# A change to a kernel

A Trainium2 kernel in raw Bass. Each change is traced through the code before it is run; then its result is given, and at the end why.

## The inputs

From the reference program:

~~~python
D_MODEL = 1024
BATCH = 1
SEQ = 1024
DEPTH = 1
N_META = 16
GRID_W = 64
BRANCH_W = D_MODEL // 2
D_MIX = 3 * BRANCH_W
NORM_EPS = 1e-6
NA_HD = 64
NA_HEADS = BRANCH_W // NA_HD
WIN_R = 8
WIN_C = 16
GLA_HEADS = 4
GLA_DV = BRANCH_W // GLA_HEADS
GLA_DK = GLA_DV // 2
GLA_KW = GLA_HEADS * GLA_DK
GLA_LR = 16
GLA_NORMALIZER = 16.0
GLA_CHUNK = 64
GLA_NORM_EPS = 1e-5
RW_N = 64
RW_HEADS = BRANCH_W // RW_N
RW_W_LORA = 64
RW_A_LORA = 64
RW_V_LORA = 32
RW_GN_EPS = 64e-5
CONV_W = 3
NA_COLS = 4 * BRANCH_W
GLA_COLS = 2 * GLA_KW + 2 * BRANCH_W + 2 * GLA_LR
RW_SHIFT_COLS = 3 * BRANCH_W + 2 * RW_W_LORA + 2 * RW_A_LORA
RW_COLS = RW_SHIFT_COLS + BRANCH_W
P_IN = NA_COLS + GLA_COLS + RW_COLS
_first_inputs = first_inputs
_narrow_inputs = first_inputs
DEPTH_2 = 2
N_MIXERS = 2
HEAD_DIM = 64
N_Q_HEADS = D_MODEL // HEAD_DIM
N_KV_HEADS = N_Q_HEADS // 4
GQA_GROUP = N_Q_HEADS // N_KV_HEADS
WINDOW = 128
BLOCK = 128
ROT_DIM = HEAD_DIM // 4
ROPE_THETA = 500000.0
def setup_inputs(seed=0):
    out = dict(first_inputs(seed))
    for name, value in second_inputs(seed + 1).items():
        if name != "x":
            out[name + "_2"] = value
    return out
def setup_inputs(seed=0):
    import zlib
    import numpy as np
    out = dict(_drawn_inputs(seed))
    spreads = {}
    factors = {'attn_sink_2': 64.0, 'lru_b_rgate_2': 55.421, 'lru_b_igate_2': 33.595}
    for name, (base, spread) in spreads.items():
        noise = np.random.default_rng([zlib.crc32(name.encode()), seed]).standard_normal(out[name].shape)
        drawn = base * np.exp(spread * noise) if base else spread * noise
        out[name] = __import__('jax').numpy.asarray(drawn.astype(out[name].dtype))
    for name, factor in factors.items():
        out[name] = (out[name] * factor).astype(out[name].dtype)
    return out
~~~

## The kernel

This version passes the check below. Parts that the changes do not touch are left out, as marked.

~~~python
from contextlib import ExitStack, contextmanager
import numpy as np
import concourse.bass as bass
from concourse import mybir
F32 = mybir.dt.float32
I32 = mybir.dt.int32
U32 = mybir.dt.uint32
ALU = mybir.AluOpType
ACT = mybir.ActivationFunctionType
AX = mybir.AxisListType
P = 128
D = 1024
# ... lines 13 to 18 left out
COLS = X0 + SEQ
NT = SEQ // P
# ... lines 21 to 34 left out
DECAY = float(np.exp(-0.5))
ALPHA = 4 ** 0.25
LN_EPS = 1e-5
NE, FF, CAP = 16, 1024, 128
HALF_FF = FF // 2
SLABS = 24
# ... lines 41 to 43 left out
        self.sem, self.n = sem, 0
    def up(self, by=1):
        self.n += by
        return self.sem, by
    def now(self):
        return self.sem, self.n
# ... lines 50 to 67 left out
    def sem(self, name):
        t = Tally(self.ctx.enter_context(self.nc.semaphore(f"{name}_{self.number}")))
        self.tallies.append(t)
        return t
# ... lines 72 to 74 left out
        for first in [n for n in numbers if n - 1 not in numbers]:
# ... lines 76 to 89 left out
        st = Stage(k, sb, ctx)
        yield st
        st.restart()
def constants(k, sb):
    gp, done = k.nc.gpsimd, k.constants_done
    c = {name: sb(name, [P, P], F32) for name in ("ident", "ones", "before", "after", "upto", "from")}
    c.update((name, sb(name, [P, CH], F32)) for name in ("upto64", "from64"))
# ... lines 97 to 101 left out
    def keep_where(ap, cols, base, col, part):
        gp.wait_ge(*done.now())
        gp.affine_select(out=ap, in_=ap, compare_op=ALU.is_ge, fill=0.0, base=base, pattern=[[col, cols]],
                         channel_multiplier=part).then_inc(*done.up())
    for name, conds in (("ident", [(0, 1, -1), (0, -1, 1)]), ("ones", []), ("before", [(-1, 1, -1)]),
# ... lines 107 to 112 left out
    k.first = [sb(f"first_block{i}", [P, KD, P], F32) for i in range(2)]
# ... lines 114 to 133 left out
    k.idle_source = c["ones"]
# ... lines 135 to 139 left out
def block_one_norm(k, c, ps, io, hnT, sb):
    nc = k.nc
    with stage(k, sb) as st:
# ... lines 143 to 148 left out
        g_in, zeroed, eps_set = st.sem("norm_g_in"), st.sem("hnT_zeroed"), st.sem("eps_set")
# ... lines 150 to 154 left out
        bank = lambda i, half: ps[2 * (i % 3) + half]
# ... lines 156 to 168 left out
        def gpsimd(gp):
            gp.memset(hnT[:, :, 0:M0], 0.0).then_inc(*zeroed.up())
        def scalar(ac):
            ac.preload_act_table_set("natural_log_exp_and_others")
            for i in range(n):
# ... lines 174 to 180 left out
                ac.activation(stat[i][0:r, 0:1], stat[i][0:r, 0:1], ACT.Ln, bias=eps[0:r, :],
                              scale=1.0 / D).then_inc(*logged.up())
                ac.wait_ge(*logged.now())
                ac.activation(stat[i][0:r, 1:2], stat[i][0:r, 0:1], ACT.Exp, scale=-0.5).then_inc(*rooted.up())
# ... lines 185 to 223 left out
def project(pe, ps, w, src, spans, banks, out_rows=P):
# ... lines 225 to 239 left out
def attention_branch(k, c, ps, io, hnT, mix, sb):
    nc = k.nc
    with stage(k, sb) as st:
# ... lines 243 to 289 left out
        for b, (kind, p) in enumerate(blocks):
            at[kind, p] = (b, sum(len(span_of[x]) for x, _ in blocks[:b]))
        turns_before = lambda s: 5 * sum(s > at[K, p][1] for p in range(NP))
        kind_of = [kind for kind, _ in blocks for _ in span_of[kind]]
        def taken(s):
            by_vector = kind_of[s] == G
            return (gated if by_vector else copied).sem, sum((x == G) == by_vector for x in kind_of[:s + 1])
# ... lines 297 to 316 left out
        def setup_gpsimd(gp):
            def select(ap, base, part, h, r, q):
                gp.wait_ge(*mask_built.now())
                gp.affine_select(out=ap, in_=ap, compare_op=ALU.is_ge, fill=NEG, base=base,
# ... lines 321 to 365 left out
        def images_ready(p, rb):
            done = [2 * (3 * len(ROWS[x]) + (x in (1, 2))) for x in range(4)]
            return p * sum(done) + sum(done[:rb + 1])
# ... lines 369 to 628 left out
        def vector(ve):
            scale = CH ** -0.5
# ... lines 631 to 634 left out
            ve.tensor_scalar(b2, b2, 1.0 / scale, None, ALU.mult).then_inc(*biased.up())
# ... lines 636 to 638 left out
            for t in range(steps + 3):
# ... lines 640 to 651 left out
                if t < steps:
# ... lines 653 to 656 left out
                    for i in (2 * t, 2 * t + 1):
                        x, w = KIND[item(i)[2]], LONG[rb] * WIDE
                        ve.tensor_tensor_reduce(
                            s_sb[i % 6][:, 0:w], bank(i)[:, 0:w], image[i % 2][rb][:, x, :, :].rearrange("p r c -> p (r c)"),
                            scale, lowest[:, 0:1], ALU.add, ALU.max, stat[u][:, 0, i % 2:i % 2 + 1]).then_inc(*chain.up())
# ... lines 662 to 675 left out
def keep_masks(st, gp, done):
    keep = st.sb("keep", [P, 2, COLS])
    gp.memset(keep[:, :, :], 1.0).then_inc(*done.up())
    gp.wait_ge(*done.now())
    for d, at in ((0, 0), (1, CH - 1)):
        gp.memset(keep[:, d, :].rearrange("p (c t) -> p c t", t=CH)[:, :, at:at + 1], 0.0).then_inc(*done.up())
    return keep
def chunk_sums(ve, out, x, keep, d):
    if d == 0:
        return [ve.tensor_tensor_scan(out[:, :], keep[:, 0, :], x[:, :], 0.0, ALU.mult, ALU.add)]
    back = slice(COLS - 1, X0 - 1, -1)
    return [ve.tensor_tensor_scan(out[:, 0:X0], keep[:, 0, 0:X0], x[:, 0:X0], 0.0, ALU.mult, ALU.add),
            ve.tensor_tensor_scan(out[:, back], keep[:, 1, back], x[:, back], 0.0, ALU.mult, ALU.add)]
# ... lines 689 to 696 left out
def gla_branch(k, c, ps, io, hnT, mix, sb):
    nc = k.nc
    with stage(k, sb) as st:
        PAIRS, GROUPS = 2, NC // RB
# ... lines 701 to 703 left out
        gd, up = st.sb("gla_gd", [48, COLS]), st.sb("gla_up", [48, 2 * P])
# ... lines 705 to 711 left out
        S = [st.sb(f"gla_state{d}", [P, NC + 2, P]) for d in range(2)]
# ... lines 713 to 724 left out
        keep = keep_masks(st, nc.gpsimd, g)
# ... lines 726 to 730 left out
        units += [("sum", 0, j, h) for j in range(2) for h in range(2)]
        units += [("gate", p, j, h) for p in range(2) for h in range(2) for j in range(2)]
        units += [("sum", 1, j, h) for j in range(2) for h in range(2)]
# ... lines 734 to 740 left out
        def claim(pe, *name):
            u = number[name]
            before = sum(reads(units[x]) for x in range(u % 3, u, 3))
# ... lines 744 to 749 left out
        def emptied_by(*name):
            u = number[name]
            return emptied[u % 3].sem, sum(reads(units[x]) for x in range(u % 3, u + 1, 3))
# ... lines 753 to 800 left out
        def gpsimd(gp):
# ... lines 802 to 804 left out
            for h in HALF:
                for d, sign in ((0, 1), (1, -1)):
                    gp.wait_ge(*g.now())
                    gp.affine_select(out=mask[h, d, :], in_=mask[h, d, :], compare_op=ALU.is_ge, fill=0.0, base=0,
# ... lines 809 to 902 left out
        def sum_tensor(pe, p):
            for j in range(2):
                for h in range(2):
                    claim(pe, "sum", p, j, h)
                    pe.wait_ge(squared.sem, 4 * p + 2 * j + h + 1)
                    pe.matmul(bank("sum", p, j, h)[:, :], c["ones"][:, :],
# ... lines 909 to 977 left out
        def grow_scalar(ac, p, d):
            ac.wait_ge(summed.sem, 3 * p + 1 + 2 * d)
            ends, out = by_chunk(cum[d][:, :]), dec[p][d]
            if d == 0:
                ac.activation(out[:, :], ends[:, :, CH - 1], ACT.Exp, scale=1.0 / 16).then_inc(*ended.up())
            else:
                ac.activation(out[:, 0:1], ends[:, 0:1, CH - 1], ACT.Exp, scale=1.0 / 16).then_inc(*ended.up())
                ac.activation(out[:, 1:], ends[:, 1:, 0], ACT.Exp, scale=1.0 / 16).then_inc(*ended.up())
            ac.activation(lw[d][:, :], cum[d][:, :], ACT.Exp, scale=-1.0 / 16).then_inc(*grown.up())
            ac.wait_ge(*ended.now())
            ac.activation(cum[d][:, :], cum[d][:, :], ACT.Exp, scale=1.0 / 16).then_inc(*grown.up())
# ... lines 989 to 1001 left out
        def root_scalar(ac, p):
            for j in range(2):
                for h in range(2):
                    s = slice(512 * j, 512 * j + 512)
                    ready(ac, "sum", p, j, h)
                    ac.activation(tmp[h][:, s], bank("sum", p, j, h)[:, :], ACT.Ln, bias=eps[:, 0:1],
                                  scale=1.0 / P).then_inc(*done("sum", p, j, h))
                    ac.wait_ge(*emptied_by("sum", p, j, h))
                    ac.activation(tmp[h][:, s], tmp[h][:, s], ACT.Exp, scale=-0.5).then_inc(*rooted.up())
# ... lines 1011 to 1069 left out
        def sums_vector(ve, p, d):
# ... lines 1071 to 1075 left out
            for ins in chunk_sums(ve, cum[d], lw[d], keep, d):
# ... lines 1077 to 1193 left out
def rwkv_branch(k, c, ps, io, hnT, mix, sb):
    nc = k.nc
    with stage(k, sb) as st:
        PAIRS, GROUPS, FULL = 4, 5, 4
# ... lines 1198 to 1201 left out
        SLOTS = NC + 1 + FULL
# ... lines 1203 to 1212 left out
        S, eps = st.sb("rw_state", [P, 2, CH]), st.sb("rw_eps", [P, 1])
# ... lines 1214 to 1293 left out
        keep = keep_masks(st, nc.gpsimd, g)
# ... lines 1295 to 1300 left out
        def setup_gpsimd(gp):
            def select(ap, n, base, col, part):
                gp.wait_ge(*g.now())
                gp.affine_select(out=ap, in_=ap, compare_op=ALU.is_ge, fill=0.0, base=base, pattern=[[col, n]],
# ... lines 1305 to 1708 left out
        def out_tensor(pe, first, last):
            for u in range(first, last):
# ... lines 1711 to 1847 left out
        def copy_raw(ac, raw, bank, first, counted):
            for j, (col, n) in enumerate(SPANS):
                ac.wait_ge(projected.sem, first + j + 1)
                ac.activation(raw[:, 1 + col:1 + col + n], bank[j][:, 0:n], ACT.Copy).then_inc(*counted.up())
# ... lines 1852 to 1868 left out
        def grow_scalar(ac, p, d):
            excl, csum = temps(p)[0][2 * d:2 * d + 2]
            ac.wait_ge(summed.sem, 3 * p + 1 + 2 * d)
            ac.activation(KB[d][:, :, slot_k(d)], by_chunk(csum), ACT.Exp, scale=DECAY).then_inc(*grown.up())
            ends, out = by_chunk(csum), dec[p % 2][d]
            if d == 0:
                ac.activation(out[:, :], ends[:, :, CH - 1], ACT.Exp, scale=-DECAY).then_inc(*ended.up())
            else:
                ac.activation(out[:, 0:1], ends[:, 0:1, CH - 1], ACT.Exp, scale=-DECAY).then_inc(*ended.up())
                ac.activation(out[:, 1:], ends[:, 1:, 0], ACT.Exp, scale=-DECAY).then_inc(*ended.up())
        def alpha_scalar(ac, p, d):
            excl, col = temps(p)[0][2 * d], slice(p, p + 1)
            ac.wait_ge(excluded.sem, 2 * p + d + 1)
            ac.activation(AR[d][:, :, sa], by_chunk(excl), ACT.Exp, scale=-DECAY).then_inc(*first_grown.up())
# ... lines 1883 to 1885 left out
            ac.activation(by_chunk(excl), KB[d][:, :, slot_b(d)], ACT.Identity, bias=vec["one_k_a"][:, col],
                          scale=vec["k_a"][:, col]).then_inc(*alpha_k.up())
# ... lines 1888 to 1920 left out
        def norm_root_scalar(ac, p):
            for i in range(2):
                t = norm_tmp(p, i)
                ac.wait_ge(n_var.sem, 2 * p + i + 1)
                ac.activation(t, ps[6 + i][:, :], ACT.Ln, bias=eps[:, 0:1], scale=1.0 / CH).then_inc(*n_root.up())
                ac.wait_ge(*n_root.now())
                ac.activation(t, t, ACT.Exp, scale=-0.5).then_inc(*n_root.up())
# ... lines 1928 to 1930 left out
        def between_scalar(ac, p):
# ... lines 1932 to 1954 left out
            if new:
# ... lines 1956 to 1959 left out
                ac.activation(kk[:, s0], kx[:, s0], ACT.Square, scale=vec["k_k"][:, p:p + 1]).then_inc(*squared.up())
                if old:
                    ac.wait_ge(qp_ready.sem, 2 * G + 2)
                for d in range(2):
                    ac.activation(AR[d][:, :, sr], by_chunk(temps(p)[0][2 * d + 1]), ACT.Exp, scale=-DECAY).then_inc(*grown.up())
# ... lines 1965 to 1969 left out
                ac.activation(nrm[:, s0], nrm[:, s0], ACT.Exp, scale=-0.5).then_inc(*rooted.up())
# ... lines 1971 to 2026 left out
        def sums_vector(ve, p, d):
# ... lines 2028 to 2030 left out
            for ins in chunk_sums(ve, csum, sig_, keep, d):
# ... lines 2032 to 2308 left out
def block_one_out(k, ps, io, mix, X, sb):
    nc = k.nc
    with stage(k, sb) as st:
        BLOCKS, HALF_K, PAIRS = 12, 6, 4
        wt, first = st.sb("out_w", [P, BLOCKS, D]), st.sb("out_first", [P, BLOCKS, 4 * P])
        third = st.sb("out_third", [P, BLOCKS, 2 * P])
        w_sum, x_sum = st.sb("out_w_sums", [P, 3, HALF_K, 512]), st.sb("out_in_sums", [P, 4, HALF_K, P])
        kept = [k.first[p // 2][:, :, :].rearrange("p k c -> p (k c)")[:, 512 * (p % 2):512 * (p % 2) + 512] for p in range(PAIRS)]
# ... lines 2317 to 2353 left out
        bank = lambda p, name: ps[BANK[p][name]]
        left, right = slice(0, 512), slice(512, 1024)
        ready = lambda b, h: (w_in[b][h].sem, 16)
        weight = lambda b, cols: wt[:, b, cols]
# ... lines 2358 to 2384 left out
        def tensor(pe):
            def raw(p, b):
                m = pe.matmul(bank(p, "12b21")[:, :], rows_of(p)[:, b, row_cols(p, 0)], weight(b, left), start=b == HALF_K,
# ... lines 2388 to 2408 left out
            for p in range(PAIRS):
                if p >= 2:
                    pe.wait_ge(*((third_in.sem, 32) if p == 2 else (fourth_in.sem, 16)))
                if p == 3:
                    product(p, "12b21", block(p, 0, 1), lambda j: weight(HALF_K + j, left))
# ... lines 2414 to 2417 left out
                product(p, "s4b22", x_sum[:, 3], lambda j: weight(HALF_K + j, right))
                pe.wait_ge(w_summed.sem, w_summed_at("t1_5"))
                product(p, "s1t1", x_sum[:, 0], lambda j: weight(j, right))
# ... lines 2421 to 2449 left out
        def vector(ve):
            def sum_weights():
                for j in range(HALF_K):
                    for h in range(2):
                        ve.wait_ge(*ready(j, h))
                    ve.tensor_tensor(weight(j, right), weight(j, right), weight(j, left), ALU.subtract).then_inc(*w_summed.up())
                for j in range(HALF_K):
                    ve.wait_ge(*ready(HALF_K + j, 1))
                    ve.wait_ge(w_summed.sem, w_summed_at(f"t1_{j}"))
                    ve.tensor_tensor(w_sum[:, 0, j, :], weight(HALF_K + j, right), weight(j, right),
                                     ALU.subtract).then_inc(*w_summed.up())
                for j in range(HALF_K):
                    ve.wait_ge(w_summed.sem, w_summed_at(f"t2_{j}"))
                    ve.tensor_tensor(w_sum[:, 1, j, :], w_sum[:, 0, j, :], weight(j, left), ALU.subtract).then_inc(*w_summed.up())
                for j in range(HALF_K):
                    ve.wait_ge(*ready(HALF_K + j, 0))
                    ve.tensor_tensor(w_sum[:, 2, j, :], w_sum[:, 0, j, :], weight(HALF_K + j, left),
# ... lines 2467 to 2469 left out
            def first_joins(p):
                h = h_rows[2 * p % 4][:, left]
                ve.wait_ge(h_in[2 * p % 4].sem, 16 * (p // 2 + 1))
                join(h, kept[p], h)
# ... lines 2474 to 2485 left out
            def later_joins(p):
                u, upper, lower = kept[p], h_rows[2 * p % 4], h_rows[(2 * p + 1) % 4]
# ... lines 2488 to 2517 left out
        def scalar(ac):
# ... lines 2519 to 2524 left out
            def root(t):
                s = stat[t]
                ac.wait_ge(totalled.sem, t + 1)
                ac.activation(s[:, 2:3], s[:, 2:3], ACT.Ln, bias=eps[:, :], scale=1.0 / D).then_inc(*logged.up())
                ac.wait_ge(*logged.now())
                ac.activation(s[:, 3:4], s[:, 2:3], ACT.Exp, scale=-0.5).then_inc(*rooted.up())
# ... lines 2531 to 2559 left out
def transpose_x(nc, c, ps, X, xT, st, x_in=None):
# ... lines 2561 to 2589 left out
def windowed_attention(k, c, ps, io, X, mix, sb):
    nc = k.nc
    with stage(k, sb) as st:
        HQ, HD, PAIRS = 16, 64, 8
# ... lines 2594 to 2612 left out
        w_sum, kept, u4 = st.sb("a_w_sums", [P, 4, 4, P]), st.sb("a_kept", [P, 512]), st.sb("a_u4", [P, 512])
# ... lines 2614 to 2639 left out
        bank = lambda p, name: ps[(made_at(p, name) - 1) % 4]
        first, second = slice(0, 512), slice(512, 1024)
# ... lines 2642 to 2660 left out
        def setup_gpsimd(gp):
# ... lines 2662 to 2664 left out
            for base, col, part in ((0, 1, -1), (2 * P, -1, 1)):
                gp.wait_ge(*g.now())
                gp.affine_select(out=mask[:, :], in_=mask[:, :], compare_op=ALU.is_ge, fill=NEG, base=base,
# ... lines 2668 to 2733 left out
        def block_product(pe, p, name, weights, x):
            back, join = FREED[name]
            if join is None:
# ... lines 2737 to 2792 left out
        def qkv_scalar(ac):
            for p in range(SEVENS):
# ... lines 2795 to 2797 left out
                ac.activation(kept[:, :], bank(p, "11")[:, :], ACT.Copy).then_inc(*copied.up())
# ... lines 2799 to 2840 left out
        def join(ve, out, a, b, op=ALU.add):
            ve.tensor_tensor(out, a, b, op).then_inc(*joined.up())
        def join_raw(ve, s, a, b, op=ALU.add):
# ... lines 2844 to 2847 left out
        def qkv_vector(ve):
            sum_inputs(ve)
            ve.wait_ge(small_in.sem, 64)
            for p in range(SEVENS):
# ... lines 2852 to 2856 left out
                join_raw(ve, s, bank(p, "12b21")[:, :], kept[:, :])
# ... lines 2858 to 2863 left out
                join(ve, kept[:, :], bank(p, "s2t2")[:, :], kept[:, :])
                ve.wait_ge(*joined_at(p, "u2"))
                join(ve, u4[:, :], bank(p, "s1t1")[:, :], kept[:, :])
# ... lines 2867 to 2871 left out
                join(ve, kept[:, :], bank(p, "s3t3")[:, :], kept[:, :])
# ... lines 2873 to 2876 left out
                join_raw(ve, s + 3, kept[:, :], bank(p, "22t4")[:, :], ALU.subtract)
# ... lines 2878 to 2932 left out
        def scalar(ac):
            ac.preload_act_table_set("natural_log_exp_and_others")
            ac.wait_ge(g.sem, g.n)
            for i in range(STEPS):
# ... lines 2937 to 2957 left out
                if t is not None:
# ... lines 2959 to 2964 left out
                    ac.activation(lst[:, 4:5], lst[:, 4:5], ACT.Ln, bias=lst[:, 7:8], scale=1.0 / D).then_inc(*l_chain.up())
                    ac.wait_ge(*l_chain.now())
                    ac.activation(lst[:, 5:6], lst[:, 4:5], ACT.Exp, scale=-0.5).then_inc(*rooted.up())
        def vector(ve):
            ve.wait_ge(g.sem, g.n)
            ve.wait_ge(rotated.sem, LATE)
            for i in range(STEPS):
# ... lines 2972 to 3006 left out
                if t is not None:
# ... lines 3008 to 3018 left out
                for h, half in enumerate((first, second)):
                    t = norm_step(i, 1 + h)
                    if t is not None and t < NT - 1:
# ... lines 3022 to 3026 left out
                for h, half in enumerate((first, second)):
                    t = norm_step(i, 3 + h)
                    if t is not None and t < NT - 1:
# ... lines 3030 to 3062 left out
def lru(k, c, ps, io, X, mix, sb):
    nc = k.nc
    with stage(k, sb) as st:
        BLK, N, PAIRS = 256, 4, 4
        xT, gT = st.sb("xT", [P, KD, SEQ]), st.sb("l_gT", [P, KD, SEQ])
        wb = k.first + [st.sb(f"w_block{i}", [P, KD, P]) for i in (2, 3)]
        w_sum, kept, u4 = st.sb("l_w_sums", [P, 4, 4, P]), st.sb("l_kept", [P, 512]), st.sb("l_u4", [P, 512])
# ... lines 3070 to 3087 left out
        kept_out = [sq[:, 0:512], sq[:, 512:1024], kept[:, :], flat_raw[:, 1536:2048]]
        w3 = w_blocks(io["lru_w_in_2"][0])
        small_in, zeroed, series, grown = st.sem("l_small_in"), st.sem("l_zeroed"), st.sem("l_series"), st.sem("l_series_exp")
# ... lines 3091 to 3095 left out
        scaled_in, decayed, tanhed, moved, united, rooted, first, scanned = (st.sem(n) for n in (
            "scaled_in", "decayed", "tanhed", "moved", "united", "rooted", "first", "scanned"))
# ... lines 3098 to 3116 left out
        bank = lambda use: ps[use % 8]
# ... lines 3118 to 3143 left out
        weight = lambda q, x, down: wb[(2 * q + x) % 4][:, 4 * down:4 * down + 4, :]
# ... lines 3145 to 3151 left out
        def setup_gpsimd(gp):
            gp.memset(raw[:, :, :], 0.0).then_inc(*zeroed.up())
            gp.wait_ge(*zeroed.now())
            gp.memset(eps[:, :], LN_EPS).then_inc(*zeroed.up())
        def setup_scalar(ac):
            ac.wait_ge(series.sem, 1)
            ac.activation(sm[0][:, :, :], sm[0][:, :, :], ACT.Exp).then_inc(*grown.up())
            ac.wait_ge(zeroed.sem, 2)
# ... lines 3160 to 3218 left out
        def tensor(pe):
# ... lines 3220 to 3227 left out
            def projection(q):
# ... lines 3229 to 3232 left out
                product(q, "11", weight(q, 0, 0), b11)
                product(q, "12b21", weight(q, 0, 1), b21)
# ... lines 3235 to 3244 left out
                product(q, "22t4", weight(q, 1, 1), x_part(3))
# ... lines 3246 to 3303 left out
        def scalar(ac):
            def keep(q):
                ac.wait_ge(made.sem, made_at(q, "11"))
                if q:
                    ac.wait_ge(joined.sem, joined_at(q - 1, "21"))
                ac.activation(kept[:, :], bank(use_of(q, "11"))[:, :], ACT.Copy).then_inc(*copied.up())
            def gelu_square(n):
                ac.wait_ge(convolved.sem, 8 * (n + 1))
                for x, last in enumerate(("12", "21")):
                    ac.wait_ge(joined.sem, joined_at(2 * n + 1, last))
                    ac.activation(raw[:, x, 2:2 + SEQ], gT[:, 2 * n + x, :], ACT.Square).then_inc(*gsq.up())
            def gelu_sigmoid(n):
                for x in range(2):
                    ac.wait_ge(gpoly.sem, 4 * n + 2 * x + 2)
                    ac.activation(raw[:, x, 2:2 + SEQ], raw[:, x, 2:2 + SEQ], ACT.Sigmoid,
                                  scale=2 * (2 / np.pi) ** 0.5).then_inc(*gsig.up())
# ... lines 3320 to 3330 left out
            def decay(n, u):
# ... lines 3332 to 3334 left out
                ac.activation(aa[u][:, :], rr[u][:, :], ACT.Exp, scale=rate).then_inc(*decayed.up())
                ac.activation(rr[u][:, :], rr[u][:, :], ACT.Tanh, scale=rate).then_inc(*tanhed.up())
# ... lines 3337 to 3340 left out
            def roots(n, us):
                for u in us:
                    ac.wait_ge(united.sem, 4 * n + u + 1)
                    ac.activation(rr[u][:, :], rr[u][:, :], ACT.Sqrt, scale=-1.0).then_inc(*rooted.up())
            keep(0)
            ac.wait_ge(series.sem, series.n)
            for n in range(N):
                keep(2 * n + 1)
# ... lines 3349 to 3363 left out
                for u in range(4):
                    decay(n, u)
                    if u == 1:
                        keep(2 * n + 2)
# ... lines 3368 to 3376 left out
            for t in range(NT):
# ... lines 3378 to 3381 left out
                ac.activation(s[:, 4:5], s[:, 4:5], ACT.Ln, bias=eps[:, :], scale=1.0 / D).then_inc(*l_chain.up())
                ac.wait_ge(*l_chain.now())
                ac.activation(s[:, 5:6], s[:, 4:5], ACT.Exp, scale=-0.5).then_inc(*rstd.up())
        def vector(ve):
# ... lines 3386 to 3400 left out
            def join_first(q):
                ve.wait_ge(made.sem, made_at(q, "12b21"))
                ve.wait_ge(copied.sem, q + 1)
                join(block_out(q, 0, left), bank(use_of(q, "12b21"))[:, :], kept[:, :])
            def join_second(q):
                ve.wait_ge(made.sem, made_at(q, "s2t2"))
                ve.wait_ge(joined.sem, joined_at(q, "11"))
                join(kept[:, :], bank(use_of(q, "s2t2"))[:, :], kept[:, :])
                ve.wait_ge(joined.sem, joined_at(q, "u2"))
                join(u4[:, :], bank(use_of(q, "s1t1"))[:, :], kept[:, :])
                ve.wait_ge(joined.sem, joined_at(q, "u4"))
                join(block_out(q, 0, right), bank(use_of(q, "s4b22"))[:, :], u4[:, :])
            def join_third(q):
                ve.wait_ge(made.sem, made_at(q, "s3t3"))
                join(block_out(q, 1, right), bank(use_of(q, "s3t3"))[:, :], u4[:, :])
                join(kept[:, :], bank(use_of(q, "s3t3"))[:, :], kept[:, :])
                ve.wait_ge(joined.sem, joined_at(q, "u3"))
                ve.wait_ge(made.sem, made_at(q, "22t4"))
                join(block_out(q, 1, left), kept[:, :], bank(use_of(q, "22t4"))[:, :], ALU.subtract)
            def convolve(n):
                for x, last in enumerate(("12", "21")):
                    ve.wait_ge(joined.sem, joined_at(2 * n, last))
# ... lines 3423 to 3587 left out
        def gpsimd(gp):
            def sum_weights(q):
                a11, a12, a21, a22 = (weight(q, x, down) for x in range(2) for down in range(2))
# ... lines 3591 to 3646 left out
def moe(k, c, ps, io, layer, X, rows, out, sb):
    nc, core = k.nc, k
    with stage(k, sb) as st:
# ... lines 3650 to 3653 left out
        xg, xs, hs = st.sb("m_picked", [P, D]), st.sb("m_picked_T", [P, D]), st.sb("m_hidden_T", [P, FF])
        hid, ys, wr = st.sb("m_hidden", [P, FF]), st.sb("m_ys", [P, D]), k.router[layer]
# ... lines 3656 to 3660 left out
        SLOTS, FAST = 4 + NT, 2
        places, counts = st.sb("m_places", [P, P]), [st.sb(f"m_counts{x}", [P, NT, SLOTS]) for x in range(FAST)]
        row0 = st.sb("m_row", [P, SEQ])
        rank, junk, chosen = st.sb("m_rank", [P, FAST, NT]), [st.sb(f"m_junk{i}", [P, 512]) for i in range(4)], st.sb("m_chosen", [P, NT, P])
        landed = [st.sem(f"slab_landed{i}") for i in range(SLABS + 4)]
        taken, brought, row_in = (st.sem(n) for n in ("logits_taken", "logits_turned", "row_in"))
        rows_saved, rows_out = k.rows_saved, (k.rows_out.sem, 16 * NT * (layer + 1))
        turned, even, odd, logits, maxed, exped, inverted, affed, aff_turned, aff_taken = (st.sem(n) for n in (
            "turned", "even_copied", "odd_copied", "logits", "maxed", "exped", "inverted", "affed", "aff_turned", "aff_taken"))
        topped, top_turned, picked = st.sem("topped"), st.sem("top_turned"), st.sem("picked")
# ... lines 3671 to 3677 stand in the diff
        used, sig, acted, h_turned, h_even, h_odd, y_even, y_odd = (st.sem(n) for n in (
            "used", "sigmoid", "acted", "h_turned", "h_even", "h_odd", "y_even", "y_odd"))
        ln_in, y_in, total = st.sem("ln_in"), [st.sem(f"y_in{t}") for t in range(NT)], [st.sem(f"total{i}") for i in range(2)]
        mean, squared, varied, rooted, scaled, stored, out_done = (st.sem(n) for n in (
# ... lines 3682 to 3684 left out
        dst, lst = x_rows if out is None else out[0], st.sb("m_last_stats", [P, 6])
        grown, y_out, eps = st.sem("grown"), [st.sem(f"y_rows_out{i}") for i in range(4)], st.sb("ln_eps", [P, 1])
        made, kept, joined, w_summed, x_summed = (st.sem(n) for n in (
            "products", "first_kept", "joined", "weights_summed", "tokens_summed"))
        SEVEN = range(FAST, NE - 1)
# ... lines 3690 to 3712 left out
        tokens_of = lambda e: spare[2][:, :, :].rearrange("p k t -> p (k t)") if e in SEVEN and e % 2 == 0 else xs[:, :]
# ... lines 3714 to 3717 left out
        first_kept, u2, u3, c22 = junk
        c21, c12 = row0[:, 0:512], row0[:, 512:1024]
        place = lambda e, i: SLABS + i if e in SEVEN and e % 2 == 0 and i < 4 else i
        slot = lambda e, i: (second[:, i, :, :] if place(e, i) >= SLABS else ring[:, i, :, :])
        quarter = lambda e, q, j: slot(e, 4 * q + j).rearrange("p x c -> p (x c)")
# ... lines 3723 to 3726 left out
        def landed_at(e, i):
            if e in SEVEN and i < 16:
                return quarter_in[quarter_slot(e, i // 4)].sem, 16 * sum(
                    x in SEVEN and quarter_slot(x, i // 4) == quarter_slot(e, i // 4) for x in range(e + 1))
            at = place(e, i)
            return landed[at].sem, 16 * sum(place(x, i) == at and not (x in SEVEN and i < 16) for x in range(e + 1))
# ... lines 3733 to 3744 left out
        def sync(sp):
            def load(e, i):
                sp.dma_start(slot(e, i), slab(e, i)).then_inc(*landed[place(e, i)].up(16))
# ... lines 3748 to 3791 left out
                    sp.wait_ge(used.sem, used_at(e, i + 1))
                    load(e + 1, i)
        def spread_bank(x, t):
# ... lines 3795 to 3805 stand in the diff
            pe.matmul(ps[7][:, 0:P], c["ones"][:, :], c["before"][:, :]).then_inc(*placed.up())
            for k in range(NT + 2):
                if 1 <= k <= NT:
# ... lines 3809 to 3831 left out
                if k >= 2:
                    u = (k - 2) % 3
                    pe.wait_ge(affed.sem, k - 1)
                    if k == 2:
                        pe.wait_ge(places_in.sem, 1)
                    elif k >= 4:
# ... lines 3838 to 3849 stand in the diff
            def turn_tokens(e):
                pe.wait_ge(gathered.sem, 16 * (e + 1))
                for b in range(KD):
                    m = pe.transpose(ps[4 + b // 4][:, (b % 4) * P:(b % 4) * P + P], xg[:, b * P:(b + 1) * P],
                                     c["ident"][:, :])
                m.then_inc(*x_turned.up())
            def turn_hidden(e, h):
                pe.wait_ge(acted.sem, 4 * e + 2 * h + 2)
                for b in range(4 * h, 4 * h + 4):
                    m = pe.transpose(ps[4 + b // 2 % 2][:, (2 * h + b % 2) * P:(2 * h + b % 2) * P + P],
                                     hid[:, b * P:(b + 1) * P], c["ident"][:, :])
# ... lines 3861 to 3867 left out
            def turn_top():
                pe.wait_ge(topped.sem, 3 * CAP // 8)
                pe.wait_ge(acted.sem, 4 * (FAST - 1) + 2)
# ... lines 3871 to 3882 left out
            def weight(e, q):
# ... lines 3884 to 3887 left out
            def first_product(e):
# ... lines 3889 to 3893 left out
                product(first_bank(e), x_quarter(e, 0, 0), weight(e, 0)).then_inc(*made.up())
            def five_products(e):
# ... lines 3896 to 3899 left out
                product(ps[3], summed(3), weight(e, 2)).then_inc(*made.up())
                pe.wait_ge(w_summed.sem, w_summed_at(e, "t2_3"))
                product(ps[1], summed(2), t2).then_inc(*made.up())
                pe.wait_ge(kept.sem, e - SEVEN[0] + 1)
                product(first_bank(e), summed(0), weight(e, 1)).then_inc(*made.up())
# ... lines 3905 to 3911 left out
                product(first_bank(e), x_quarter(e, 0, 1), weight(e, 3)).then_inc(*made.up())
# ... lines 3913 to 3916 left out
            def turn_half(e, i):
                pe.wait_ge((y_even, y_odd)[i].sem, e)
                pe.wait_ge(acted.sem, 4 * e + 2 * i + 2)
                for b in range(4):
                    m = pe.transpose(ps[6 + i][:, b * P:(b + 1) * P], hid[:, 512 * i + b * P:512 * i + (b + 1) * P],
                                     c["ident"][:, :])
                m.then_inc(*h_turned.up())
            def ahead(e):
# ... lines 3925 to 3930 left out
                for d in range(EARLY):
                    multiply(e, d, xs, ps[0:2])
            def eight_products(e):
# ... lines 3934 to 3936 left out
                for d in range(EARLY if e == NE - 1 else 0, KD):
                    multiply(e, d, xs, ps[0:2])
                for d in range(KD):
                    if d == 5:
                        turn_hidden(e, 0)
                    if e == 0 and d == 0:
                        pe.wait_ge(counted.sem, COUNTS[1])
                    if e == 0 and d == 4:
                        list_tensor(pe, 1, ps[7])
                    multiply(e, 8 + d, xs, ps[2:4])
            turn_tokens(0)
            for e in range(NE):
# ... lines 3949 to 3971 left out
                for d in range(KD):
# ... lines 3973 to 3977 left out
                    if d == 1 and e == FAST - 1:
                        turn_top()
                    if d == 6 and e < SEVEN[0] and e != FAST - 1:
                        turn_tokens(e + 1)
                    multiply(e, 16 + d, hs, ps[6:8])
                if e == FAST - 1:
                    turn_tokens(e + 1)
            if out is None:
                keep(52)
        def scalar(ac):
# ... lines 3988 to 3990 left out
            for k in range(NT + 2):
# ... lines 3992 to 4004 left out
                    ac.wait_ge(spread[0].sem, t + 1)
                    ac.activation(row0[:, t * P:t * P + P], spread_bank(0, t), ACT.Copy).then_inc(*row_in.up())
                if k < NT:
# ... lines 4008 to 4013 stand in the diff
                    if t >= 4:
                        ac.wait_ge(y_out[t % 4].sem, 16 * (t // 4))
                    ac.activation(x, X[:, t, :], ACT.Copy, scale=ALPHA).then_inc(*grown.up())
# ... lines 4017 to 4025 left out
            def keep_first(e):
# ... lines 4027 to 4029 left out
                ac.activation(first_kept[:, :], first_bank(e)[:, :], ACT.Copy).then_inc(*kept.up())
            def sigmoid_half(e, i):
                ac.wait_ge(joined.sem, joined_at(e, ("11", "21")[i]))
                ac.activation(hid[:, 512 * i:512 * i + 512], (first_kept[:, :], c21)[i], ACT.Sigmoid).then_inc(*sig.up())
            def copy_half(e, i):
                ac.wait_ge(h_turned.sem, 2 * e + i + 1)
                ac.activation(hs[:, :].rearrange("p (s b r t) -> p s b r t", s=2, b=4, r=2)[:, :, :, i, :],
                              ps[6 + i][:, :].rearrange("p (b s t) -> p s b t", b=4, s=2), ACT.Copy).then_inc(*h_even.up())
            def sigmoid(e, h):
                ac.wait_ge(used.sem, used_at(e, 8 * (h + 1)))
                ac.activation(hid[:, HALF_FF * h:HALF_FF * h + HALF_FF], ps[2 * h][:, :], ACT.Sigmoid).then_inc(*sig.up())
            def copy_hidden(e, h):
                ac.wait_ge(h_turned.sem, 2 * e + h + 1)
                ac.activation(hs[:, 512 * h:512 * h + 256], ps[4][:, 256 * h:256 * h + 256], ACT.Copy).then_inc(*h_even.up())
# ... lines 4044 to 4049 left out
            def row_root(t):
# ... lines 4051 to 4054 left out
                ac.activation(s[:, 1:2], s[:, 1:2], ACT.Ln, bias=eps[:, :], scale=1.0 / D).then_inc(*varied.up())
                ac.wait_ge(*varied.now())
                ac.activation(s[:, 2:3], s[:, 1:2], ACT.Exp, scale=-0.5).then_inc(*rooted.up())
            copy_tokens(0)
            scaled_rows()
            for e in range(NE - 1):
# ... lines 4061 to 4081 left out
                ac.wait_ge(picked.sem, 2 * min(e + 1, FAST + 1))
                ac.activation(ys[:, 0:512], ps[6][:, :], ACT.Copy, scale=gates[:, e:e + 1]).then_inc(*y_even.up())
                if e in SEVEN:
                    ac.activation(ys[:, 512:], ps[7][:, :], ACT.Copy, scale=gates[:, e:e + 1]).then_inc(*y_odd.up())
# ... lines 4086 to 4106 left out
                row_root(t)
            ac.wait_ge(last_chain.sem, 2)
            ac.activation(junk_row[1], xg[:, :], ACT.Square, bias=lst[:, 3:4], accum_out=lst[:, 4:5]).then_inc(*last_squared.up())
            ac.wait_ge(*last_squared.now())
# ... lines 4111 to 4122 stand in the diff
        def count_own_vector(ve, x, t):
            count_vector(ve, x, t, t, t + 1, ALU.is_gt, c["ones"], 2)
            count_vector(ve, x, t, t, t + 1, ALU.is_equal, c["after"], 3)
# ... lines 4126 to 4138 stand in the diff
            for t in range(NT):
                if x:
                    ve.wait_ge(listed[x - 1].sem, 1)
                ve.tensor_scalar(chosen[:, t, :], places[:, :], rank[:, x, t:t + 1], None, ALU.is_equal).then_inc(*marked[x].up())
        def pick_vector(ve, x, bank):
            ve.wait_ge(listed[x].sem, 1)
            ve.tensor_scalar(tokens[:, x:x + 1], bank[:, NE:NE + 1], 0.25, None, ALU.add).then_inc(*picked.up())
            ve.tensor_copy(gates[:, x:x + 1], bank[:, x:x + 1]).then_inc(*picked.up())
        def vector(ve):
            ve.tensor_reduce(aff[:, 0, NE:], c["after"][:, :], AX.X, ALU.add).then_inc(*numbered.up())
# ... lines 4149 to 4155 stand in the diff
                    ve.wait_ge(brought.sem, k)
                    ve.tensor_reduce(stat[u][:, 0:1], ps[2 * u + 1][:, 0:NE], AX.X, ALU.max).then_inc(*maxed.up())
                    ve.wait_ge(*maxed.now())
                    ve.tensor_scalar(stat[u][:, 1:2], stat[u][:, 0:1], -1.0, None, ALU.mult).then_inc(*maxed.up())
# ... lines 4160 to 4163 left out
                if k >= 2:
                    t = k - 2
                    ve.wait_ge(aff_turned.sem, t + 1)
                    ve.tensor_copy(affT[:, t * P:t * P + P], ps[2 * (t % 3)][0:NE, 0:P]).then_inc(*aff_taken.up())
# ... lines 4168 to 4179 stand in the diff
            for t in range(NT):
                count_before_vector(ve, 1, t)
                count_own_vector(ve, 1, t)
                count_behind_vector(ve, 1, t)
# ... lines 4184 to 4192 left out
            def rounds(first, last):
                for i in range(first, last):
                    round_of_eight(i)
            def copy_tokens(e):
                ve.wait_ge(x_turned.sem, e + 1)
                ve.tensor_copy(xs[:, 512:1024], ps[5][:, :]).then_inc(*x_odd.up())
# ... lines 4199 to 4224 left out
            def join(e):
                ve.wait_ge(made.sem, made_at(e, "s2t2"))
                ve.wait_ge(kept.sem, e - SEVEN[0] + 1)
# ... lines 4228 to 4247 left out
                ve.tensor_tensor(hid[:, 0:512], hid[:, 0:512], c12, ALU.mult).then_inc(*acted.up())
# ... lines 4249 to 4254 left out
                ve.tensor_tensor(hid[:, 512:1024], hid[:, 512:1024], c22[:, :], ALU.mult).then_inc(*acted.up())
# ... lines 4256 to 4259 left out
            def act(e, h):
                s = slice(HALF_FF * h, HALF_FF * h + HALF_FF)
                ve.wait_ge(sig.sem, 2 * e + h + 1)
                ve.tensor_tensor(hid[:, s], hid[:, s], ps[2 * h][:, :], ALU.mult).then_inc(*acted.up())
                ve.wait_ge(*acted.now())
                ve.tensor_tensor(hid[:, s], hid[:, s], ps[2 * h + 1][:, :], ALU.mult).then_inc(*acted.up())
            def copy_hidden(e, h):
                ve.wait_ge(h_turned.sem, 2 * e + h + 1)
                ve.tensor_copy(hs[:, 512 * h + 256:512 * h + 512], ps[5][:, 256 * h:256 * h + 256]).then_inc(*h_odd.up())
            def scale_out(e):
# ... lines 4270 to 4274 left out
                ve.wait_ge(picked.sem, 2 * min(e + 1, FAST + 1))
                ve.tensor_scalar(ys[:, 512:], ps[7][:, :], gates[:, e:e + 1], None, ALU.mult).then_inc(*y_odd.up())
# ... lines 4277 to 4298 left out
            ve.tensor_copy(tokens[:, FAST:], ps[0][:, FAST:NE]).then_inc(*picked.up())
            ve.tensor_copy(gates[:, FAST:], ps[0][:, NE + FAST:2 * NE]).then_inc(*picked.up())
# ... lines 4301 to 4356 left out
            ve.scalar_tensor_tensor(ys[:, :], xg[:, :], lst[:, 3:4], g, ALU.add, ALU.mult).then_inc(*last_chain.up())
            ve.wait_ge(*last_chain.now())
            ve.wait_ge(last_rooted.sem, 2)
            ve.scalar_tensor_tensor(ys[:, :], ys[:, :], lst[:, 5:6], b, ALU.mult, ALU.add).then_inc(*last_done.up())
        def gpsimd(gp):
# ... lines 4362 to 4364 left out
            def sum_tokens(e):
# ... lines 4366 to 4373 left out
                gp.wait_ge(x_summed.sem, x_summed_at(e, "s1"))
                gp.tensor_tensor(x_sum(2), x_sum(0), a11, ALU.subtract).then_inc(*x_summed.up())
                gp.wait_ge(x_summed.sem, x_summed_at(e, "s2"))
                gp.tensor_tensor(x_sum(3), a12, x_sum(2), ALU.subtract).then_inc(*x_summed.up())
# ... lines 4378 to 4383 stand in the diff
            for e in range(NE - 1):
                if e < SEVEN[0]:
                    gp.wait_ge(x_turned.sem, e + 1)
                    gp.wait_ge(picked.sem, 2 * min(e + 2, FAST + 1))
# ... lines 4388 to 4404 left out
                gp.indirect_dma_start(y_rows[:, :], bass.IndirectOffsetOnAxis(ap=tokens[:, e:e + 1], axis=0), ys[:, :],
# ... lines 4406 to 4412 left out
            gp.indirect_dma_start(dst[:, :], bass.IndirectOffsetOnAxis(ap=tokens[:, NE - 1:NE], axis=0), ys[:, :],
# ... lines 4414 to 4419 left out
        def norm_sync(sp):
# ... lines 4421 to 4429 left out
            if out is None:
# ... lines 4431 to 4459 left out
        ps = [ctx.enter_context(nc.psum_tensor(f"bank{i}", [P, 512], F32)) for i in range(8)]
# ... lines 4461 to 4484 left out
def rope_tables():
# ... lines 4486 to 4488 left out
    cos, sin, turn = np.ones((P, SEQ), np.float32), np.zeros((P, SEQ), np.float32), np.zeros((P, P), np.float32)
# ... lines 4490 to 4517 left out
~~~

## The check

Each version is built for the chip and then run in the instruction-level simulator with its race detector on. The run must end, and the outputs must be finite and agree with the reference within bounds. A version can fail by a data race, a semaphore race, a deadlock, NaN or inf, wrong values, a read of memory that it has not written, or a refusal by the build. The simulator fills memory that was never written with NaN and refuses most reads of bytes that still belong to an earlier tile. The race detector takes semaphore waits and drains, with what follows from them, as order. Queue order serves between TensorE's matmuls and transposes, except in the row-tile case below; on another engine it does not order a compute instruction's write after an earlier compute instruction's read, whatever the distance. It also counts as data races, when nothing orders them, two engines on one PSUM bank and 32-partition quadrant, reads included; two matmuls from different row tiles of one tiling mode into one bank and quadrant; and two Pool instructions in which different Q7 cores both read or both write the same 16 partitions, the cores being counted from each operand's start partition. A wait on an engine's compute instruction covers its earlier compute instructions. Most reads of SBUF or PSUM bytes last written under another tensor's name are refused, padding included.

## Change 1, to the kernel above

~~~diff
--- before.py
+++ after.py
@@ -3671,7 +3671,12 @@
         zeroed, numbered, placed, places_in = (st.sem(n) for n in ("zeroed", "numbered", "places", "places_in"))
         spread, ranked, marked, listed = ([st.sem(f"{n}{x}") for x in range(FAST)] for n in (
             "spread", "ranked", "marked", "listed"))
-        counted, first_counts = st.sem("counted"), sum((t > 0) + (t > 4) + 2 + t % 4 for t in range(NT)) + 4
+        counted, first_counts = st.sem("counted"), sum((t > 0) + (t > 4) + 2 for t in range(NT))
+        before_done = lambda t: sum((x > 0) + (x > 4) + 2 for x in range(t)) + (t > 0) + (t > 4)
+        ahead_of = {1: xs[:, 896:1024], 2: xs[:, 640:896], 3: ys[:, 512:896], 4: ys[:, 0:512], 5: xs[:, 0:640],
+                    6: hs[:, 0:768], 7: hid[:, 0:896]}
+        behind = lambda t: ps[4 if t == NT - 1 else 5][:, 256 + NT * t:256 + NT * t + t]
+        added, subtracted = st.sem("counts_added"), st.sem("counts_subtracted")
         COUNTS = (first_counts, first_counts + 36)
         gathered, scattered = k.swaps[layer]
         x_turned, x_even, x_odd = (st.sem(n) for n in ("x_turned", "x_even", "x_odd"))
@@ -3795,11 +3800,17 @@
             return ps[2 + t // 4][:, t % 4 * P:t % 4 * P + P] if x else ps[6 + t % 2][:, 0:P]
         def spread_tensor(pe, x, t):
             pe.transpose(spread_bank(x, t), aff[:, t, x:x + 1].broadcast_to([P, P]), c["ident"][:, :]).then_inc(*spread[x].up())
+        def add_counts_tensor(pe, t):
+            pe.wait_ge(counted.sem, before_done(t))
+            for i in range(t):
+                m = pe.matmul(behind(t)[:, i:i + 1], ahead_of[t][:, P * i:P * i + P], c["ones"][:, 0:1])
+            m.then_inc(*added.up())
         def list_tensor(pe, x, bank):
             for t in range(NT):
                 pe.wait_ge(marked[x].sem, t + 1)
                 m = pe.matmul(bank[:, 0:NE + 1], chosen[:, t, :], aff[:, t, :], start=t == 0, stop=t == NT - 1)
             m.then_inc(*listed[x].up())
+        ADDED_AT = {8: (1, 2, 3, 4), 9: (5, 6)}
         def tensor(pe):
             def keep(n):
                 keep_streaming(pe, core, ps[5], n)
@@ -3838,12 +3849,14 @@
                         pe.wait_ge(row_in.sem, k - 3)
                     spread_tensor(pe, 0, k - 2)
                     pe.transpose(ps[2 * u][0:NE, 0:P], aff[:, k - 2, 0:NE], c["ident"][:, :]).then_inc(*aff_turned.up())
-                if k >= NT:
-                    keep(8)
+                for t in ADDED_AT.get(k, ()):
+                    add_counts_tensor(pe, t)
             pe.wait_ge(aff_taken.sem, NT)
             for t in range(NT):
                 spread_tensor(pe, 1, t)
-            keep(16)
+            add_counts_tensor(pe, NT - 1)
+            pe.wait_ge(subtracted.sem, NT - 2)
+            keep(5)
             list_tensor(pe, 0, ps[4])
             keep(24)
             pe.wait_ge(picked.sem, 2)
@@ -4008,6 +4021,12 @@
                     u = k % 3
                     ac.wait_ge(logits.sem, k + 1)
                     ac.activation(raw[u][:, :], ps[2 * u][:, 0:P], ACT.Copy).then_inc(*taken.up())
+            def subtract_counts(t):
+                ac.wait_ge(added.sem, max(t, NT - 2))
+                ac.activation(counts[0][:, 0:t, 4 + t:5 + t].rearrange("p i x -> p (i x)"), behind(t), ACT.Copy,
+                              scale=-1.0).then_inc(*subtracted.up())
+            for t in range(1, NT):
+                subtract_counts(t)
             def scaled_rows():
                 for t in range(NT):
                     x = ys[:, :] if t % 4 == 1 else spare[(2, 0, 0, 1)[t % 4]][:, :, :].rearrange("p k t -> p (k t)")
@@ -4111,12 +4130,13 @@
             ac.activation(lst[:, 4:5], lst[:, 4:5], ACT.Ln, bias=eps[:, :], scale=1.0 / D).then_inc(*last_rooted.up())
             ac.wait_ge(*last_rooted.now())
             ac.activation(lst[:, 5:6], lst[:, 4:5], ACT.Exp, scale=-0.5).then_inc(*last_rooted.up())
-        def count_vector(ve, x, t, first, last, op, weight, slot):
+        def count_vector(ve, x, t, first, last, op, weight, slot, kept=None):
             n = last - first
             if counted.n >= 4:
                 ve.wait_ge(counted.sem, counted.n - 3)
             row = ps[2 + first // 4][:, first % 4 * P:first % 4 * P + n * P] if x else row0[:, first * P:last * P]
-            ve.scalar_tensor_tensor(junk[counted.n % 4][:, 0:n * P].rearrange("p (k j) -> p k j", j=P),
+            place = junk[counted.n % 4][:, 0:n * P] if kept is None else kept[:, first * P:last * P]
+            ve.scalar_tensor_tensor(place.rearrange("p (k j) -> p k j", j=P),
                                     row.rearrange("p (k j) -> p k j", j=P), aff[:, t, x:x + 1],
                                     weight[:, :].unsqueeze(1).broadcast_to([P, n, P]), op, ALU.mult,
                                     accum_out=counts[x][:, t, slot:slot + 1]).then_inc(*counted.up())
@@ -4126,13 +4146,15 @@
         def count_before_vector(ve, x, t):
             for i, (first, last) in enumerate(((0, min(t, 4)), (4, t))):
                 if first < last:
-                    count_vector(ve, x, t, first, last, ALU.is_ge, c["ones"], i)
+                    count_vector(ve, x, t, first, last, ALU.is_ge, c["ones"], i, None if x else ahead_of[t])
         def count_behind_vector(ve, x, t):
             for i, (first, last) in enumerate(((t + 1, 4), (max(t + 1, 4), NT))):
                 if first < last:
                     count_vector(ve, x, t, first, last, ALU.is_gt, c["ones"], 4 + i)
         def choose_vector(ve, x):
             ve.wait_ge(counted.sem, COUNTS[x])
+            if x == 0:
+                ve.wait_ge(subtracted.sem, NT - 1)
             ve.tensor_reduce(rank[:, x, :], counts[x][:, :, :], AX.X, ALU.add).then_inc(*ranked[x].up())
             ve.wait_ge(*ranked[x].now())
             ve.wait_ge(places_in.sem, 1)
@@ -4149,7 +4171,7 @@
             ve.wait_ge(*numbered.now())
             for t in range(1, NT):
                 ve.tensor_scalar(aff[:, t, NE:], aff[:, 0, NE:], float(P * t), None, ALU.add).then_inc(*numbered.up())
-            ve.wait_ge(zeroed.sem, FAST)
+            ve.wait_ge(zeroed.sem, FAST + NT - 1)
             for k in range(NT + 2):
                 if 1 <= k <= NT:
                     u = (k - 1) % 3
@@ -4168,12 +4190,6 @@
                     ve.wait_ge(row_in.sem, t + 1)
                     count_before_vector(ve, 0, t)
                     count_own_vector(ve, 0, t)
-                    for i in range(t if t < 4 else 0):
-                        count_vector(ve, 0, i, t, t + 1, ALU.is_gt, c["ones"], 4 + t)
-                    for i in range(4, t):
-                        count_vector(ve, 0, i, t, t + 1, ALU.is_gt, c["ones"], 4 + t)
-            for i in range(4):
-                count_vector(ve, 0, i, 4, NT, ALU.is_gt, c["ones"], 4 + 4)
             choose_vector(ve, 0)
             pick_vector(ve, 0, ps[4])
             ve.wait_ge(spread[1].sem, NT)
@@ -4378,6 +4394,9 @@
                 gp.tensor_tensor(x_sum(1), a11, a21, ALU.subtract).then_inc(*x_summed.up())
             for x in range(FAST):
                 gp.memset(counts[x][:, :, :], 0.0).then_inc(*zeroed.up())
+            for t in range(NT - 1):
+                gp.wait_ge(*zeroed.now())
+                gp.memset(counts[0][:, t, 4:5], float(P * (NT - 1 - t))).then_inc(*zeroed.up())
             gp.wait_ge(*rows_out)
             gp.wait_ge(picked.sem, 2)
             gather(0)
~~~

### Trace

1. Hunks in order.
   - Semaphores: `first_counts` is recomputed; `before_done`, `ahead_of` (slices of `xs`, `ys`, `hs`, `hid`), `behind` (columns of ps[4]/ps[5]), `added` and `subtracted` are new.
   - TensorE: `add_counts_tensor` and `ADDED_AT` replace `keep(8)` at k = 8, 9; after the second spreads come `add_counts_tensor(pe, NT - 1)`, a wait on `subtracted`, and `keep(5)` in place of `keep(16)`.
   - ScalarE: `subtract_counts` for t = 1..7 writes `counts[0]`.
   - VectorE: `count_vector` gains `kept`; `count_before_vector` stores its comparisons for x = 0; `choose_vector` waits on `subtracted`; the `zeroed` wait grows to 9; the first expert's behind-counts are removed.
   - GpSimd: seven memsets of slot 4.

2. Do the counts of `counted` agree? For x = 0, t = 0 gives 2, t = 1..4 give 3 each, t = 5..7 give 4 each: 26, and `first_counts` is 26. For x = 1 the behind calls number 3 (t = 0..2) plus 7 (t = 0..6), so 26 + 10 = 36, matching `first_counts + 36`. `before_done(1)` = 2 + 1 = 3, `before_done(4)` = 11 + 1 = 12, `before_done(7)` = 22 + 2 = 24. In each block the before-counts are issued ahead of the own-counts, so each value names the last before-count of block t. These numbers hold.

3. Is the arithmetic the same rank? `ahead_of[t][p, j]` is 1 where `row0` token j is >= token p of block t. The matmul uses it as stationary operand with `c["ones"][:, 0:1]` moving, so output partition j of column i is the number of p in block t that token j of block i beats or ties. The old value was the number of p strictly greater, which is 128 minus that. For i = 0 the base is 128·7 in slot 4 and seven subtractions go to slots 5..11; for i = 6 the base is 128 and one subtraction goes to slot 11; for i = 7 slot 4 stays 0. `SLOTS` is 4 + 8 = 12, so slot 4 + 7 = 11 is inside. The sums are small integers, exact in fp32, and the tie rule is kept.

4. Are the kept slices large enough, disjoint and wholly written? The widths are 128, 256, 384, 512, 640, 768, 896 for t = 1..7. `xs` holds 0:640, 640:896, 896:1024; `ys` holds 0:512 and 512:896; `hs` and `hid` hold one each. None overlap. For t = 7 the calls are (0,4) and (4,7), writing columns 0:512 and 512:896; the matmuls read 0:896. For t = 0 no call is made, so the missing key `ahead_of[0]` is never looked up. The read is of bytes written under the same name, after the wait on `counted`.

5. Does the rotation of `junk` survive? Each call waits for `counted.n - 3`, the completion of the call four earlier, and the index is still `counted.n % 4`. Calls that skip `junk` only leave a slot unused. The local name `place` hides the lambda `place` only within `count_vector`, and its parameter `kept` hides the semaphore there too; neither outer name is needed inside.

6. Can TensorE at k = 8 write ps[5] while another engine still reads it? ps[5] is `ps[2 * u + 1]` for u = 2, last used at k = 6 (token 5). `add_counts_tensor(pe, 1)` waits only for `counted` 3, which VectorE can reach at its k = 3, so that wait alone would not cover the k = 6 read. But earlier in the same trip TensorE executes `pe.wait_ge(affed.sem, k - 1)`, which is 7 at k = 8. The seventh affinity belongs to token 6, so token 5's maximum and its exponent, on which token 5's affinity rests, are over. At k = 9 there is no `brought` work, and VectorE's last such read at k = 8 is of ps[3]. The `affed` wait closes it.

7. Is ps[4] free for t = 7? Its last loop use is the transpose of token 5 at k = 7, copied out into `affT` with `aff_taken`; `pe.wait_ge(aff_taken.sem, NT)` stands before the second spreads and the addition. The second spreads go to ps[2] and ps[3]. Free.

8. Do ScalarE's reads collide with TensorE's writes? For t = 1..6 `subtract_counts` waits for `max(t, 6)` = 6, so all ps[5] additions are done before the first read; t = 7 waits for 7 and reads ps[4] columns 312:319. `keep(5)` writes ps[5] and comes after `subtracted` >= 6, when all six ps[5] reads are over. The seventh read may overlap that, but it is in ps[4]. `list_tensor(pe, 0, ps[4])` waits on `marked[0]`, which VectorE raises after `choose_vector` has waited for `subtracted` 7. The one-column matmuls rely on the default flags, as `pe.matmul(ps[7][:, 0:P], ...)` does; each start clears bits, not data, per the Trainium skill's PSUM page, and nothing accumulates across them.

9. Deadlock: TensorE at k = 8 waits for `counted` 12, VectorE's k = 6 work, which needs the token 4 row spread at TensorE's k = 6. At k = 9 `before_done(6)` = 14 + 4 + 2 = 20 is VectorE's k = 8 work, needing token 6's transpose and row, both issued at k = 8 ahead of the additions there. The t = 7 addition needs 24, VectorE's k = 9, fed by TensorE's k = 9. ScalarE reaches `subtract_counts` after its own row loop, and TensorE waits on it only after issuing all seven additions. VectorE's wait for 7 has no one waiting on it earlier. No cycle shows.

10. Are the `counts[0]` writers ordered? GpSimd's base memsets each wait for the preceding ones, and 2 + 7 = 9 is `FAST + NT - 1`, waited for before VectorE's loop. ScalarE's writes follow through `counted` and `added`. VectorE may be writing slots 0..3 meanwhile; ScalarE writes slots 5..11, other bytes. The reduce waits for `counted` 26 and `subtracted` 7.

11. Are the borrowed buffers released before reuse? ScalarE's `copy_tokens(0)` and `scaled_rows`, which rewrites `ys` at t = 1, stand after its own wait for `added` 7, covering all TensorE reads and the VectorE writes before them. VectorE's copy to `xs` waits for `x_turned`, raised later by TensorE. `hid` is written by a sigmoid gated on `used`, and `hs` after `h_turned`, both later TensorE work. Earlier uses in left-out lines cannot be seen.

12. Are the operands legal? Stationary 128x128 fp32, moving 128x1, output one fp32 column; ScalarE reads PSUM and writes SBUF with `ACT.Copy` and a scale, a form already in the kernel. The output view `rearrange("p i x -> p (i x)")` joins a stride-12 dimension with one of length 1; it is describable as a single step, but the builder's handling of it is not shown in the printed lines.

13. Weighing: no certain fault was met. The riskiest new access is the write of ps[5] at k = 8, closed by `pe.wait_ge(affed.sem, k - 1)`, with the later reuse closed by `pe.wait_ge(subtracted.sem, NT - 2)`. What remains is the unit-dimension view and unseen early uses of `xs`, `ys`, `hs`, `hid`. The forecast is a pass.

Verdict before the run: it passes the check (chance of passing: 83 in 100).

### Result

The version passed the check. It also gave the right result on a Trainium2 chip.

## Why change 1 passed

A near version failed with a data race:

~~~text
PsumBankConflict: PSUM bank conflict (core 0): Activation READ(bank7) and the earlier PE WRITE(bank7) both use PSUM bank 7, partitions 0-31, and nothing orders them: the earlier instruction is PE instruction #10649 and engine Activation is only synchronized with PE instructions through #10643.
Prior Instruction I-20932 :  PE Matmult out=[dt.float32@bank7_set+300:[[512, 128], [1, 1]]] in=[dt.float32@ones_set:[[128, 128], [1, 1]], dt.float32@m_picked_T_10_set+512:[[1024, 128], [1, 128]]] start_tensor_calc=True stop_tensor_calc=True tile_size=(128, 128) tile_position=(0, 0)  update:S[counts_added_10]++1
[cut]
~~~

From that version to this one:

~~~diff
--- before.py
+++ after.py
@@ -3676,5 +3676,5 @@
         ahead_of = {1: xs[:, 896:1024], 2: xs[:, 640:896], 3: ys[:, 512:896], 4: ys[:, 0:512], 5: xs[:, 0:640],
                     6: hs[:, 0:768], 7: hid[:, 0:896]}
-        behind = lambda t: ps[7][:, 256 + NT * t:256 + NT * t + t]
+        behind = lambda t: ps[4 if t == NT - 1 else 5][:, 256 + NT * t:256 + NT * t + t]
         added, subtracted = st.sem("counts_added"), st.sem("counts_subtracted")
         COUNTS = (first_counts, first_counts + 36)
@@ -3856,4 +3856,5 @@
                 spread_tensor(pe, 1, t)
             add_counts_tensor(pe, NT - 1)
+            pe.wait_ge(subtracted.sem, NT - 2)
             keep(5)
             list_tensor(pe, 0, ps[4])
@@ -4022,5 +4023,5 @@
                     ac.activation(raw[u][:, :], ps[2 * u][:, 0:P], ACT.Copy).then_inc(*taken.up())
             def subtract_counts(t):
-                ac.wait_ge(added.sem, t)
+                ac.wait_ge(added.sem, max(t, NT - 2))
                 ac.activation(counts[0][:, 0:t, 4 + t:5 + t].rearrange("p i x -> p (i x)"), behind(t), ACT.Copy,
                               scale=-1.0).then_inc(*subtracted.up())
~~~

It could most easily break on a PSUM bank shared by TensorE's count matmuls and ScalarE. `behind` puts t = 1..6 in ps[5] and t = 7 in ps[4]. `max(t, NT - 2)` holds every ps[5] read until `added` is 6, so all those writes are done. `pe.wait_ge(subtracted.sem, NT - 2)` holds `keep(5)`, which writes ps[5], until those six reads are over. `pe.wait_ge(affed.sem, k - 1)` is the guard before the first ps[5] write.

The near version kept every t in ps[7] and waited only for `added` t. Its message names bank 7, offset 300: 256 + 8·5 + 4, so t = 5, i = 4; the weight offset 512 is 128·4 in `xs`. ScalarE was synchronized only through #10643, not with #10649. The message does not say which read it was: likely the copy of token 7's row from ps[7], or an early `subtract_counts`. Moving the counts to ps[5] and ps[4] removes the first pairing; the longer wait removes the second.

The deciding rule is that two engines on one bank and quadrant need an order, reads included and whatever the columns. The check, the message and the Trainium skill's PSUM page agree on it.

The trace in hindsight. The forecast was right. Step 8 decided it: six `added` before the first ps[5] read, six `subtracted` before `keep(5)`, and ps[4] for t = 7. Step 6 closed the entry to ps[5] rightly: 7 at k = 8 lies beyond token 5, though its link from the exponent to `affed` rests on left-out lines. Recounted and holding: 26, 36, 3, 12, 20, 24, nine memsets, columns 312:319. The pass settles step 12's doubt about the joined unit dimension, and for the simulator step 11's doubt about earlier uses of `xs`, `ys`, `hs` and `hid` in left-out lines. The chip run gave the right result.

To carry over. When small TensorE results that ScalarE drains piecemeal are placed in a PSUM bank, check the bank and 32-partition quadrant, not the columns: any two accesses there by different engines need an order, both before the first write and after the last read.
